# A change to a kernel

A Trainium2 kernel in Tile. Each change is traced through the code before it is run; then its result is given, and at the end why.

## The inputs

From the reference program:

~~~python
D_MODEL = 1024
BATCH = 1
SEQ = 512
DEPTH = 1
DEC_BATCH = 1
DEC_SEQ = 2048
PAST_LEN = 128
POOL_WINDOWS = (2, 4, 8, 16)
POOL_GROUPS = len(POOL_WINDOWS)
POOL_WIDTH = D_MODEL // 2
POOL_GROUP_DIM = POOL_WIDTH // POOL_GROUPS
N_HEADS = 8
QK_NOPE_DIM = 64
QK_ROPE_DIM = 32
QK_HEAD_DIM = QK_NOPE_DIM + QK_ROPE_DIM
V_HEAD_DIM = 64
Q_LORA_RANK = 256
KV_LORA_RANK = 128
ATTN_WIDTH = N_HEADS * V_HEAD_DIM
MIX_WIDTH = POOL_WIDTH + ATTN_WIDTH
IN_PROJ_WIDTH = POOL_WIDTH + Q_LORA_RANK + KV_LORA_RANK + QK_ROPE_DIM
Q_BLOCK = 128
ROPE_THETA = 10000.0
D_FF = 2816
CONV_WIDTH = 3
EPS = 1e-6
kernel_name = 'hymba_pool_mla_convffn_encoder'
_drawn_inputs = setup_inputs
def setup_inputs(seed: int = 0) -> dict:
    key = jax.random.key(seed)
    ks = jax.random.split(key, 20)
    f32 = jnp.float32
    def normal(k, shape, scale):
        return jax.random.normal(k, shape, f32) * scale
    def gain(k, shape):
        return 1.0 + 0.02 * jax.random.normal(k, shape, f32)
    return {
        'x_prompt': normal(ks[0], (BATCH, SEQ, D_MODEL), 1.0),
        'x_sample': normal(ks[1], (DEC_BATCH, DEC_SEQ, D_MODEL), 1.0),
        'norm_mix_g': gain(ks[2], (DEPTH, D_MODEL)),
        'w_in': normal(ks[3], (DEPTH, D_MODEL, IN_PROJ_WIDTH), D_MODEL ** -0.5),
        'q_norm_g': gain(ks[4], (DEPTH, Q_LORA_RANK)),
        'w_uq': normal(ks[5], (DEPTH, Q_LORA_RANK, N_HEADS * QK_HEAD_DIM), Q_LORA_RANK ** -0.5),
        'kv_norm_g': gain(ks[6], (DEPTH, KV_LORA_RANK)),
        'w_ukv': normal(ks[7], (DEPTH, KV_LORA_RANK, N_HEADS * (QK_NOPE_DIM + V_HEAD_DIM)), KV_LORA_RANK ** -0.5),
        'w_pool': normal(ks[8], (DEPTH, POOL_GROUPS, POOL_GROUP_DIM, POOL_GROUP_DIM), POOL_GROUP_DIM ** -0.5),
        'pool_scale': gain(ks[9], (DEPTH, POOL_WIDTH)),
        'w_out': normal(ks[10], (DEPTH, MIX_WIDTH, D_MODEL), MIX_WIDTH ** -0.5),
        'norm_ffn_g': gain(ks[11], (DEPTH, D_MODEL)),
        'w_up': normal(ks[12], (DEPTH, D_MODEL, 2 * D_FF), D_MODEL ** -0.5),
        'conv_w': normal(ks[13], (DEPTH, CONV_WIDTH, 2 * D_FF), CONV_WIDTH ** -0.5),
        'conv_b': normal(ks[14], (DEPTH, 2 * D_FF), 0.02),
        'w_down': normal(ks[15], (DEPTH, D_FF, D_MODEL), D_FF ** -0.5),
        'final_norm_g': gain(ks[16], (D_MODEL,)),
    }
def setup_inputs(seed=0):
    import zlib
    import numpy as np
    out = dict(_drawn_inputs(seed))
    spreads = {}
    factors = {'norm_mix_g': 4.712,
     'q_norm_g': 8.0,
     'kv_norm_g': 8.0,
     'pool_scale': 4.962,
     'norm_ffn_g': 13.149,
     'conv_b': 13.503,
     'final_norm_g': 8.164}
    for name, (base, spread) in spreads.items():
        noise = np.random.default_rng([zlib.crc32(name.encode()), seed]).standard_normal(out[name].shape)
        drawn = base * np.exp(spread * noise) if base else spread * noise
        out[name] = jnp.asarray(drawn.astype(out[name].dtype))
    for name, factor in factors.items():
        out[name] = (out[name] * factor).astype(out[name].dtype)
    return out
~~~

## The kernel

This version passes the check below. Parts that the changes do not touch are left out, as marked.

~~~python
import math
from contextlib import ExitStack
import numpy as np
import concourse.bass as bass
import concourse.tile as tile
from concourse import bass_isa, mybir
from concourse.masks import make_identity
from concourse._compat import with_exitstack
F16 = mybir.dt.float16
F32 = mybir.dt.float32
F32R = mybir.dt.float32r
I32 = mybir.dt.int32
AF = mybir.ActivationFunctionType
ALU = mybir.AluOpType
AX = mybir.AxisListType
PSUM = bass.MemoryType.PSUM
DRAM = bass.MemoryType.DRAM
P = 128
D = 1024
KT = D // P
POOL_W = 512
# ... lines 22 to 32 left out
HALO = 8
CT = 256
# ... lines 35 to 41 left out
def encoder(ctx, tc, ins, outs, seq_names=("x_prompt", "x_sample")):
# ... lines 43 to 52 left out
    NF = DFF // P
    cpool = ctx.enter_context(tc.tile_pool(name="const", bufs=1))
    dram = ctx.enter_context(tc.tile_pool(name="dram", bufs=1, space=DRAM))
    def tp(name, bufs, side="left", **kw):
# ... lines 57 to 59 left out
    ident = small([P, P], "ident")
    make_identity(nc, ident)
# ... lines 62 to 67 left out
    def pow2_scale(m, k, p=cpool, bufs=None):
# ... lines 69 to 79 left out
        dve.tensor_scalar(out=c.bitcast(I32), in0=c.bitcast(I32), scalar1=0x7F800000, scalar2=None,
# ... lines 81 to 99 left out
    def split(hi, lo, src, scale=1.0):
        splits((hi, lo, src, scale))
    def splits(*parts):
        for hi, _, src, scale in parts:
            if isinstance(scale, float):
                act.activation(hi, src, AF.Copy, scale=scale)
            else:
                act.activation(hi, src, AF.Identity, scale=scale)
        for hi, lo, src, scale in parts:
            if isinstance(scale, float) and scale == 1.0:
                dve.tensor_tensor(out=lo, in0=src, in1=hi, op=ALU.subtract)
            else:
                dve.scalar_tensor_tensor(out=lo, in0=src, scalar=scale, in1=hi, op0=ALU.mult, op1=ALU.subtract)
    def scale_in_place(src, scale):
        dve.tensor_scalar(out=src, in0=src, scalar1=scale, scalar2=None, op0=ALU.mult)
    def split_by_pool(hi, lo, src, scale):
        if scale is not None:
            scale_in_place(src, scale)
        act.activation(hi, src, AF.Copy)
        pool.tensor_tensor(out=lo, in0=src, in1=hi, op=ALU.subtract)
# ... lines 120 to 175 left out
    with tp("wA", 1) as wA, tp("pA", 2) as pA, tc.manual_schedule():
# ... lines 177 to 212 left out
        def norm_steps(p, src, name, xn, ssq, by_act=False):
# ... lines 214 to 217 left out
            if by_act:
                dve.tensor_scalar(out=r, in0=r, scalar1=1024.0, scalar2=None, op0=ALU.mult)
                for t in range(NT):
                    act.activation(xn[:, t, :], src[:, t, :], AF.Identity, scale=r[:, t:t + 1])
# ... lines 222 to 227 left out
        def norm_T(ps, xn, hT, name, kp, g0):
            tpt = ps.tile([P, 2, CT], F32, name=f"tp_{name}{kp}", tag="mm" if ps is psM else "tp")
            for j in range(2):
                k = 2 * kp + j
                for t in range(NT):
                    pe.transpose(tpt[:, j, t * P:(t + 1) * P], xn[:, t, k * P:(k + 1) * P], ident)
# ... lines 234 to 275 left out
        def amax(col, src, axis=AX.X, dst=None):
            d = am if dst is None else dst
            dve.tensor_reduce(d[:, col:col + 1], src, axis=axis, op=ALU.max, apply_absolute_value=True)
# ... lines 279 to 281 left out
        pe.transpose(gps[:, :23], grow, ident[:23, :23])
# ... lines 283 to 289 left out
        def w_lat_max(k):
            amax(k, w_lat_r[:, 2 * k:2 * k + 2, :], AX.XY, dst=amp)
        w_lat_max(0)
        for _ in rows:
# ... lines 294 to 302 left out
        sg, _ = pow2_scale(amr[:, 0:4], 0)
# ... lines 304 to 313 left out
        sw, _ = pow2_scale(amr[:, 4:5], 15)
# ... lines 315 to 325 left out
        for _ in steps:
# ... lines 327 to 329 left out
        amax(4, w_up_r[:, 0:2, :], AX.XY, dst=amp)
        for _ in rows:
            pass
        amax(5, w_up_r[:, 2:4, :], AX.XY, dst=amp)
# ... lines 334 to 343 left out
                    lp = psM.tile([P, 512], F32, name=f"lp_{ch['id']}{t}", tag="mm")[:, 0:LATW]
                else:
                    lp = psL.tile([P, LATW], F32, name=f"lp_{ch['id']}{t}", tag="lat")
# ... lines 347 to 357 left out
                    junk = pA.tile([P, D], F32, name=f"junkl_{ch['id']}{t}{j}", tag="junk", bufs=1)
# ... lines 359 to 362 left out
        def lat_norm(k):
# ... lines 364 to 370 left out
            for t in range(NT):
                lp = ch["lps"][t]
                act.activation(latn[:, t, 0:QL], lp[:, 0:QL], AF.Identity, scale=r2[:, 2 * t:2 * t + 1])
                act.activation(latn[:, t, QL:QL + KVL], lp[:, QL:QL + KVL], AF.Identity,
                               scale=r2[:, 2 * t + 1:2 * t + 2])
# ... lines 376 to 384 left out
            pool.tensor_tensor(out=krr[:, :, 0:16], in0=krr[:, :, 0:16], in1=kt_[:, :, 0:16], op=ALU.subtract)
            pool.tensor_tensor(out=krr[:, :, 16:32], in0=krr[:, :, 16:32], in1=kt_[:, :, 16:32], op=ALU.add)
            ch["krr"] = krr
        def split_up(a, b):
            for k in range(a, b):
                hi, lo = (w_in_s[:, k, i, 0:POOL_W] for i in range(2))
                if k % 2:
                    split_by_pool(hi, lo, w_up_r[:, k, :], None)
                else:
                    split(hi, lo, w_up_r[:, k, :], swu[:, 0:1])
# ... lines 395 to 398 left out
        for k in range(2, 4):
            amax(4 + k, w_up_r[:, 2 * k:2 * k + 2, :], AX.XY, dst=amp)
# ... lines 401 to 403 left out
        swu, _ = pow2_scale(amr[:, 5:6], 15)
# ... lines 405 to 408 left out
        for k in range(4):
            pe.transpose(cps[:, k, :], crow[:, k, :], ident[:2 * NF, :2 * NF])
# ... lines 411 to 427 left out
        def upool(k, m):
# ... lines 429 to 442 left out
            if j == 1:
                act.activation(u[:, 2 * mp:2 * mp + 2, HALO:HALO + CT], ups, AF.Copy, scale=pow2(-21))
        def lat_T(k, part):
            ch = chunks[k]
            id_, latn, s, a0 = ch["id"], ch["latn"], ch["s"], ch["a0"]
            if part == 0:
                ch["lT"] = pA2.tile([P, 3, 2, CT], F16, name=f"lT_{id_}", tag="lT", bufs=2)
            lT = ch["lT"]
            t_ = psA.tile([P, 2, CT], F32, name=f"tl_{id_}{part}", tag="tp")
            if part == 0:
                for j in range(2):
                    for t in range(NT):
                        pe.transpose(t_[:, j, t * P:(t + 1) * P], latn[:, t, j * P:(j + 1) * P], ident)
# ... lines 456 to 458 left out
            for t in range(NT):
                pe.transpose(t_[:, 0, t * P:(t + 1) * P], latn[:, t, QL:QL + KVL], ident)
                pe.transpose(t_[:RD, 1, t * P:(t + 1) * P], ch["krr"][:, t, :], ident)
# ... lines 462 to 464 left out
        def keys_values(k, part):
            ch = chunks[k]
            id_, lT, s, a0 = ch["id"], ch["lT"], ch["s"], ch["a0"]
            if part == 0:
# ... lines 469 to 485 left out
        def queries(k):
# ... lines 487 to 503 left out
            dve.tensor_tensor(out=qa, in0=qps, in1=ch["rc"][:, 0:1, :].to_broadcast([P, 2, CT]), op=ALU.mult)
# ... lines 505 to 514 left out
        def pool_sums(k, u, eng):
            ch = chunks[k]
            c, last, id_ = ch["c"], ch["last"], ch["id"]
            W = CT + 2 * HALO
            bufs_ = [pA2.tile([P, 4, W], F32, name=f"s{id_}_{j}", tag=f"s{j}", bufs=1) for j in range(2)]
            cur, lo, hi = u, 0, W
            for lev in range(4):
                nxt = bufs_[lev % 2]
                if lev == 0:
                    lo += 1
                    x, y = cur[:, lev:, lo - 1:hi - 1], cur[:, lev:, lo:hi]
                else:
                    d = 2 ** (lev - 1)
                    lo, hi = lo + d, hi - d
                    x, y = cur[:, lev:, lo - d:hi - d], cur[:, lev:, lo + d:hi + d]
                eng.tensor_tensor(out=nxt[:, lev:, lo:hi], in0=x, in1=y, op=ALU.add)
                cur = nxt
                yield
            mid = slice(HALO, HALO + CT)
# ... lines 534 to 541 left out
            for g, w in enumerate(WINDOWS):
                sm = bufs_[g % 2][:, g, mid]
                dve.scalar_tensor_tensor(out=sm, in0=sm, scalar=1.0 / w, in1=u[:, g, mid],
                                         op0=ALU.mult, op1=ALU.subtract)
                yield
            for j, a, tmp in es:
                dve.tensor_tensor(out=bufs_[j][:, j::2, HALO + a:2 * HALO + a], in0=tmp,
                                  in1=u[:, j::2, HALO + a:2 * HALO + a], op=ALU.subtract)
# ... lines 550 to 599 left out
        amax(6, w_ukv_r[:, :, 0, :], AX.XY)
        amax(7, w_ukv_r[:, :, 1, :], AX.XY)
        amax(8, uq_v[:, :, :, 0:ND], AX.XYZ)
        amax(9, uq_v[:, :, :, ND:QKD], AX.XYZ)
        amax(10, w_pl_r, AX.XY)
        all_max(6, 11)
        skv, _ = pow2_scale(amr[:, 6:8], 15)
        swk, swv = skv[:, 0:1], skv[:, 1:2]
        swp, _ = pow2_scale(amr[:, 10:11], 15)
# ... lines 609 to 613 left out
        swq, _ = pow2_scale(qm, 15)
# ... lines 615 to 623 left out
        def split_uq(k):
            src = uq_v[:, k]
            hi, lo = (w_uq_s[:, k, i, :] for i in range(2))
            split(v(hi, 0, 512, ND), v(lo, 0, 512, ND), src[:, :, 0:ND], swq[:, 0:1])
            splits(*((v(hi, c, c + P, HR), v(lo, c, c + P, HR), src[:, :, r:r + HR], swqb[:, 0:1])
# ... lines 629 to 717 left out
        lat_T(k, 1)
        keys_values(k - 1, 1)
        sums(4)
        sums()
        keys_values(k, 0)
        keys_values(k, 1)
        queries(k)
        mix()
        psA_cm.close()
    wC = out_ctx.enter_context(tp("wC", 1))
    w_o = wC.tile([P, 9, D], F32, name="w_o")
    iswo = wC.tile([P, 1], F32, name="iswo")
    f2 = wC.tile([P, 8], F32, name="f2")
    def w_o_part(m, part):
        return w_o[:, m, part * 512:part * 512 + 512].bitcast(F16)
    def prep_w_out(raw):
        am2 = raw.tile([P, 17], F32, name="am2", bufs=1)
        wo = ins["w_out"][0].rearrange("(k p) n -> p k n", p=P)
        for m in range(8):
            nc.sync.dma_start(w_o[:, m + 1, :], wo[:, m, :])
            yield
        for m in range(8):
            f = rho[:, m:m + 1] if m < 4 else ikv[:, 0:1]
            dve.tensor_copy(f2[:, m:m + 1], f)
            yield
            for hf in range(2):
                dve.tensor_reduce(am2[:, 2 * m + hf:2 * m + hf + 1], w_o[:, m + 1, hf * 512:hf * 512 + 512], axis=AX.X,
                                  op=ALU.max, apply_absolute_value=True)
                yield
            am_ = am2[:, 2 * m:2 * m + 2]
            dve.tensor_scalar(out=am_, in0=am_, scalar1=f2[:, m:m + 1], scalar2=None, op0=ALU.mult)
        dve.tensor_reduce(am2[:, 16:17], am2[:, 0:16], axis=AX.X, op=ALU.max, apply_absolute_value=True)
        yield
        amr2 = raw.tile([P, 1], F32, name="amr2", bufs=1)
        pool.partition_all_reduce(amr2, am2[:, 16:17], channels=P, reduce_op=bass_isa.ReduceOp.max)
        yield
        swo, swo_i = pow2_scale(amr2, 15)
        dve.tensor_copy(iswo, swo_i)
        dve.tensor_scalar(out=f2, in0=f2, scalar1=swo[:, 0:1], scalar2=None, op0=ALU.mult)
        yield
        for m in range(2):
            yield from split_w_out(m, 4)
    def split_w_out(m, n=2):
        w = D // n
        for j in range(n):
            c = slice(j * w, j * w + w)
            split(w_o_part(m, 0)[:, c], w_o_part(m, 1)[:, c], w_o[:, m + 1, c], f2[:, m:m + 1])
            yield
    pCa = out_ctx.enter_context(tp("pCa", 2))
    psS_cm = ExitStack()
    psS = psS_cm.enter_context(tp("psS", 6, space=PSUM))
    def c_load_m(k):
        if k >= NC:
            return
        ch = chunks[k]
        s, a0, id_ = ch["s"], ch["a0"], "C" + ch["id"]
        ch["ot"] = pCa.tile([P, NT, 512], F32, name=f"ot_{id_}", tag="ot")
        nc.sync.dma_start(ch["ot"], s["ma"][a0:a0 + CT, :].rearrange("(t p) c -> p t c", p=P))
        ch["mpt"] = pCa.tile([P, 2, 4, CT], F16, name=f"mpt_{id_}", tag="mpt")
        nc.sync.dma_start(ch["mpt"], s["mp"][:, :, :, a0:a0 + CT])
    def c_oT(k, mp, n=2, ps=None):
        if k >= NC:
            return
        ch = chunks[k]
        id_ = "C" + ch["id"]
        if mp == 0:
            ch["mat"] = pCa.tile([P, 2, 4, CT], F16, name=f"mat_{id_}", tag="mat")
        mat = ch["mat"]
        if ps is None:
            ps = psY.tile([P, 2, CT], F32, name=f"tpo_{id_}{mp}", tag="tp")
        m0 = mp * n
        for j in range(n):
            for t in range(NT):
                pe.transpose(ps[:, j, t * P:(t + 1) * P], ch["ot"][:, t, (m0 + j) * P:(m0 + j + 1) * P], ident)
        split(mat[:, 0, m0:m0 + n, :], mat[:, 1, m0:m0 + n, :], ps)
    def c_mm(ch, t, nn, m, ps):
        for i, (a, b) in enumerate(THREE):
            pe.matmul(ps, ch["mpt" if m < 4 else "mat"][:, a, m % 4, t * P:(t + 1) * P],
                      w_o_part(m, b)[:, nn * 512:(nn + 1) * 512],
                      start=m == 0 and i == 0, stop=m == 7 and i == 2)
# ... lines 798 to 807 stand in the diff
            nkt = S // P
            nq = min(2, nkt) if nkt <= 4 else 1
            w = nq * P
            assert nkt * w <= 2048
            n = 512 // w
            banks = [(t, min(t + n, nkt)) for t in range(0, nkt, n)]
            ne = min(3, len(banks))
            for h in range(H):
                for q0 in range(0, S, w):
                    units.append(dict(s=s, h=h, q0=q0, nq=nq, w=w, nkt=nkt, banks=banks, early=range(ne),
                                      late=range(ne, len(banks)), first=q0 == 0, st={}))
        heads = [(s, h) for s in seqs for h in range(H)]
        state = {}
        nbank = [0]
        def bank(name):
            nbank[0] += 1
            return (psS if nbank[0] % 7 else psT).tile([P, 512], F32, name=name, tag="st")
        def st_scores(i, b):
            u = units[i]
            s, h, w = u["s"], u["h"], u["w"]
            if u["first"] and b == 0:
                j = [x for x in range(len(heads)) if heads[x][0] is s and heads[x][1] == h][0]
                if j + 1 < len(heads) and j > 0:
                    load_head(*heads[j + 1])
            kt, qt = loaded[(s["base"], h)]
            st = u["st"][b] = bank(f"st_{i}_{b}")
            t0, t1 = u["banks"][b]
            for t in range(t0, t1):
                for n, (x, y) in enumerate(THREE):
                    pe.matmul(st[:, (t - t0) * w:(t - t0 + 1) * w], kt[:, x, t * P:(t + 1) * P],
                              qt[:, y, u["q0"]:u["q0"] + w], start=n == 0 and t == t0, stop=n == 2,
                              skip_group_check=True)
        def st_max(i, b):
            u = units[i]
# ... lines 842 to 863 stand in the diff
            return state["x", i]
        def st_T(i):
            u = units[i]
            xp = side_tile(i - 1)
            old = units[i - 1 - LAG]["nq"] if i > LAG else 1
            u["alone"] = u["nq"] > 1 or old > 1
            u["mrp"] = xp[:, 512 - u["w"]:] if u["alone"] else xp[:, 129:129 + P]
            xp = u["xp"] = xp[:, 512 - u["w"]:]
            for j in range(u["nq"]):
                pe.matmul(xp[:, j * P:(j + 1) * P], u["mx"][:, j * P:(j + 1) * P], ident, is_transpose=True,
                          start=u["alone"], stop=True, skip_group_check=True)
        def st_redT(i):
            u = units[i]
            nq = u["nq"]
# ... lines 878 to 905 stand in the diff
        def st_exp(i, b):
            u = units[i]
            if b == 0:
                u["pf"] = pB.tile([P, 2048], F32, name=f"pf_{i}", tag="pf")
            c = cols(u, b)
            act.activation(u["pf"][:, c], u["st"][b][:, :c.stop - c.start], AF.Exp, bias=ln_shift[:, 0:1],
                           scale=cs[:, 0:1])
        def st_hi(i, b):
            u = units[i]
            if "ph" not in u:
# ... lines 916 to 924 stand in the diff
            c = cols(u, b)
            pool.tensor_tensor(out=u["pl"][:, c], in0=u["pf"][:, c], in1=u["ph"][:, c], op=ALU.subtract)
        def st_pv(i, part):
            u = units[i]
            s, h, nq, nkt, w = u["s"], u["h"], u["nq"], u["nkt"], u["w"]
            if part == 0:
                op = side_tile(i + LAG) if units[min(i + LAG + 1, NU - 1)]["nq"] == 1 else bank(f"op_{i}")
                u["op"] = op[:, :2 * 129].rearrange("p (j c) -> p j c", j=2)
            op = u["op"]
            k0 = s["base"] // P
            jobs = [(j, t) for j in range(nq) for t in range(nkt)]
            n = len(jobs)
            parts = PARTS if nq == 1 else PARTS2
            for j, t in jobs[parts[part] * n // 16:parts[part + 1] * n // 16]:
                c0 = t * w + j * P
                pe.matmul(op[:, j, 0:129], u["ph"][:, c0:c0 + P], V[:, k0 + t, h, 0:129], start=t == 0, stop=False)
                pe.matmul(op[:, j, 64:129], u["pl"][:, c0:c0 + P], V[:, k0 + t, h, 64:129], start=False,
                          stop=t == nkt - 1)
        def st_out(i):
            u = units[i]
            s, h, nq, op = u["s"], u["h"], u["nq"], u["op"]
            qi = u["q0"] // P
            grp = qi // 4
            key = ("t", s["base"], h, grp)
            if key not in state:
                state[key] = pB.tile([P, 4, VW], F32, name=f"t_{i}", tag="tacc")
            tt = state[key]
            act.activation(tt[:, qi % 4:qi % 4 + nq, 0:129], op[:, 0:nq, 0:129], AF.Copy)
            if (qi + nq) % 4 == 0 or (qi + nq) * P == s["S"]:
                n = qi % 4 + nq
                pool.tensor_tensor(out=tt[:, :n, 64:128], in0=tt[:, :n, 64:128], in1=tt[:, :n, 0:64], op=ALU.add)
        def st_out2(i):
            u = units[i]
            s, h, nq = u["s"], u["h"], u["nq"]
            qi = u["q0"] // P
            grp = qi // 4
            tt = state["t", s["base"], h, grp]
            if (qi + nq) % 4 == 0 or (qi + nq) * P == s["S"]:
                n = qi % 4 + nq
                ri = pB.tile([P, 4], F32, name=f"ri_{i}", tag="ri")
                dve.reciprocal(ri[:, :n], tt[:, :n, 128])
                okey = ("o", s["base"], h // 2, grp)
                if h % 2 == 0:
                    state[okey] = pB.tile([P, 4, P], F32, name=f"o_{i}", tag="opair", bufs=5)
                ot = state[okey]
                b0 = (h % 2) * 64
                dve.tensor_tensor(out=ot[:, :n, b0:b0 + 64], in0=tt[:, :n, 64:128],
                                   in1=ri[:, :n].rearrange("p (n o) -> p n o", o=1).to_broadcast([P, n, 64]), op=ALU.mult)
                if h % 2 == 1:
                    r0 = grp * 512
                    nc.sync.dma_start(s["ma"][r0:r0 + n * P, (h // 2) * P:(h // 2 + 1) * P]
                                      .rearrange("(t p) c -> p t c", p=P), ot[:, :n, :])
# ... lines 977 to 983 stand in the diff
            for nn in range(2):
                if (t, nn) not in ps_first:
                    ps_first[t, nn] = psS.tile([P, 512], F32, name=f"ps_C0{t}{nn}", tag="st")
                c_mm(chunks[0], t, nn, m, ps_first[t, nn])
        def run(fn, k, *a):
            if 0 <= k < NU:
                fn(k, *a)
        def some(fn, k, bs):
            if 0 <= k < NU:
                for b in bs:
                    if b < len(units[k]["banks"]):
                        fn(k, b)
# ... lines 996 to 1001 stand in the diff
            L=lambda i: some(st_scores, i + 1, [3]),
            a=lambda i: some(st_scores, i + 2, [0]),
            b=lambda i: some(st_scores, i + 2, [1]),
            c=lambda i: some(st_scores, i + 2, [2]),
            t=lambda i: some(st_scores, i + 3, [0]),
# ... lines 1007 to 1022 stand in the diff
            l1=lambda i: some(st_lo, i, [1]),
            l2=lambda i: some(st_lo, i, [2]),
            l3=lambda i: some(st_lo, i, [3]),
            T=lambda i: run(st_T, i + 1),
            d=lambda i: run(st_redT, i + 1),
# ... lines 1028 to 1037 stand in the diff
                step[x](i)
            if i >= NU // 4 and i % 4 in (0, 1):
                next(prep, None)
            if i == NU - 8:
                for _ in prep:
                    pass
                c_load_m(0)
                c_load_m(1)
        todo = [(0, 0), (0, 1), (1, 0), (1, 1), (0, 2), (1, 2), (0, 3), (1, 3)]
        for i in range(NU, NU + LAG):
            for part in range(3):
                run(st_pv, i - LAG, part)
            run(st_out2, i - LAG - 1)
            run(st_out, i - LAG)
            m = i - NU
            if m == 1:
                for mp in range(2):
                    c_oT(0, mp, 2, psS.tile([P, 512], F32, name=f"tpo_C0{mp}", tag="st")
                         .rearrange("p (m t) -> p m t", m=2))
            if m == LAG - 1:
                st_out2(NU - 1)
            for x in range(3 * m + 2, 3 * m + 5):
                list(split_w_out(x))
            for t, m in todo[:4]:
                c_mm2(t, m)
            del todo[:4]
    mix_ctx.close()
    blocks = ffn_blocks(seqs)
    ups, downs = [x[0] for x in blocks], [x[1] for x in blocks]
    CMAX = 512
    BMAX = max(sum(n for _, _, n in b) for b in downs)
    NCH = max(len(b) for b in ups + downs)
    NTM = CMAX // P
    PIECES = [(p0, min(8, NF - p0)) for p0 in range(0, NF, 8)]
    w_up = ins["w_up"][0].rearrange("(k p) f -> p k f", p=P)
    w_dn = ins["w_down"][0].rearrange("(f p) d -> p f d", p=P)
    ffn_ctx = ExitStack()
    pW = ffn_ctx.enter_context(tp("pW", 3, "right"))
    pE = ffn_ctx.enter_context(tp("pE", 2, "right"))
    pH = ffn_ctx.enter_context(tp("pH", NCH, "right"))
    psY = ffn_ctx.enter_context(tp("psY", 2, "right", space=PSUM))
    sF = pE.tile([P, 2 * NF], F32, name="sF", bufs=1)
    sD = pE.tile([P, KT], F32, name="sD", bufs=1)
    isD = pE.tile([P, KT], F32, name="isD", bufs=1)
    invG = pE.tile([P, NF], F32, name="invG", bufs=1)
    i2 = pE.tile([P, 1], F32, name="i2", bufs=1)
    for s in seqs:
        if s["S"] > CMAX:
            s["ue"] = pE.tile([P, 2 * NF], F32, name=f"ue_{s['name']}", bufs=1)
    cw = ctab[:, 0:3, :]
    G_ = [None]
    h2, nxt = [], []
    def load_h2(bi, ci):
        if ci >= len(ups[bi]):
            return
        s, a, n = ups[bi][ci]
        last = a + n == s["S"]
        hi = a + n + (not last)
        t = pH.tile([P, 2 * KT, CMAX], F16, name=f"h2_{bi}_{ci}", tag="hy")
        m = -(-(hi - a) // 16) * 16
        a0 = min(a, s["S"] - m)
        for k in (0, KT):
            nc.sync.dma_start_transpose(t[:, k:k + KT, 0:m], s["h2"][a0:a0 + m, k * P:(k + KT) * P])
        h2.append((t.rearrange("p (k r) t -> p k r t", r=2)[:, :, :, a - a0:hi - a0], hi - a, a == 0, last))
    def h2_ready(ci, k):
        if ci >= len(ups[0]):
            return False
        s, a, n = ups[0][ci]
        return (s["base"] + min(a + n, s["S"] - 1)) // CT <= k
    def load_up(bi, f):
        raws = []
        for side in range(2):
            col = f + side * NF
            wr = pW.tile([P, KT, P], F32, name=f"wr_{bi}_{f}_{side}", tag="wr")
            nc.sync.dma_start(wr, w_up[:, :, col * P:(col + 1) * P])
            raws.append(wr)
        return raws
    sF2 = sF.rearrange("p (s f) -> p s f", s=2)
    cw2 = cw.rearrange("p k (s f) -> p k s f", s=2)
    def prep_up(bi, f, raws, ws):
        if bi == 0:
            am = pE.tile([P, 2], F32, name=f"wam_{f}", tag="wam")
            for side, wr in enumerate(raws):
                dve.tensor_reduce(am[:, side:side + 1], wr, axis=AX.XY, op=ALU.max, apply_absolute_value=True)
            ar = pE.tile([P, 2], F32, name=f"war_{f}", tag="war")
            pool.partition_all_reduce(ar, am, channels=P, reduce_op=bass_isa.ReduceOp.max)
            yield
            sc, inv = pow2_scale(ar, 15, p=pE)
            dve.tensor_copy(sF2[:, :, f], sc)
            for side in range(2):
                c = cw2[:, :, side, f:f + 1]
                dve.tensor_scalar(out=c, in0=c, scalar1=inv[:, side:side + 1], scalar2=None, op0=ALU.mult)
        for side, wr in enumerate(raws):
            col = f + side * NF
# ... lines 1132 to 1135 left out
    def up_chunk(bi, f, ci, ws, h2, gm, hook=None):
# ... lines 1137 to 1139 left out
        for side in range(2):
# ... lines 1141 to 1152 left out
            act.activation(c[:, :n], ps[:, :n], AF.Identity, scale=cw[:, 1, col:col + 1], bias=ctab[:, 3, col:col + 1])
# ... lines 1154 to 1168 left out
        dve.tensor_reduce(gm[:, ci:ci + 1], gf[:, :n], axis=AX.X, op=ALU.max, apply_absolute_value=True)
        return gf
    def up_scale(bi, f, gm):
        gmx = pE.tile([P, 1], F32, name=f"gmx_{bi}_{f}", tag="gmx")
        dve.tensor_reduce(gmx, gm[:, :len(ups[bi])], axis=AX.X, op=ALU.max)
# ... lines 1174 to 1184 left out
    def g_scale(bi, nm, f0, f1, rr):
        imx = pE.tile([P, 1], F32, name=f"imx{nm}_{bi}", tag="imx")
        dve.tensor_reduce(imx, invG[:, f0:f1], axis=AX.X, op=ALU.max)
# ... lines 1188 to 1200 left out
    def max_down(d, raws):
        am = pE.tile([P, 4], F32, name=f"dam_{d}", tag="dam")
        for pi, (p0, pn) in enumerate(PIECES):
            dve.tensor_reduce(am[:, pi:pi + 1], raws[pi][:, :pn, :], axis=AX.XY, op=ALU.max, apply_absolute_value=True)
        am1 = pE.tile([P, 1], F32, name=f"dam1_{d}", tag="dam1")
        dve.tensor_reduce(am1, am[:, :len(PIECES)], axis=AX.X, op=ALU.max)
# ... lines 1207 to 1224 left out
    def down_mm(bi, d, ci, w, f0, f1, acc, hooks=()):
        s, a, n = downs[bi][ci]
        o = sum(x[2] for x in downs[bi][:ci])
        for f in range(f0, f1):
            part = int(f == NF - 1)
            if f in (0, NF - 1):
                acc[part] = psU_[0].tile([P, 512], F32, name=f"dn{part}_{bi}_{d}_{ci}", tag="u")
            if f in hooks:
                run_post()
            for x, y in THREE:
                pe.matmul(acc[part][:, :n], w[f // 8][:, f % 8, x, :], G_[0][:, f, y, o:o + n],
                          start=f in (0, NF - 1) and (x, y) == (0, 0), stop=f >= NF - 2 and (x, y) == (1, 0))
    def down_sum(bi, d, ci, acc, ysc):
        n = downs[bi][ci][2]
        yt = pE.tile([P, CMAX], F32, name=f"yt_{bi}_{d}_{ci}", tag="c0")
        act.activation(yt[:, :n], acc[0][:, :n], AF.Identity, scale=ysc[0][:, 0:1])
# ... lines 1241 to 1243 left out
    def down_post(bi, d, ci, yt, ys, ssq):
        nt = downs[bi][ci][2] // P
        yp = psY.tile([P, 4, P], F32, name=f"yp_{bi}_{d}_{ci}", tag="tp")
        for t in range(nt):
            pe.transpose(yp[:, t, :], yt[:, t * P:(t + 1) * P], ident)
# ... lines 1249 to 1256 left out
    def gained(y, d, eng):
        g = fng[:, d * P:(d + 1) * P].rearrange("p (o c) -> p o c", o=1).to_broadcast([P, y.shape[1], P])
# ... lines 1259 to 1266 left out
    def final_norm(bi, ci, ys, ssq):
# ... lines 1268 to 1271 left out
        dve.tensor_reduce(sq[:, :nt], ssq[ci][:, :nt, :], axis=AX.X, op=ALU.add)
# ... lines 1273 to 1275 left out
        parts = 2 if end else 1
        w = D // parts
        for t in range(nt):
            for j in range(parts):
                c = slice(j * w, j * w + w)
                y = ys[ci][:, t, c]
                if t % 2:
                    act.activation(y, y, AF.Identity, scale=r[:, t:t + 1])
# ... lines 1284 to 1287 left out
    with tp("pC", 2) as pC, tc.manual_schedule():
# ... lines 1289 to 1300 left out
        def c_add(ch, t, ps):
            xt = ch["xt"]
            for nn in range(2):
                c = slice(nn * 512, (nn + 1) * 512)
                dve.scalar_tensor_tensor(out=xt[:, t, c], in0=ps[t, nn], scalar=iswo[:, 0:1], in1=xt[:, t, c],
                                         op0=ALU.mult, op1=ALU.add)
        def c_norm(k):
# ... lines 1308 to 1317 left out
            for t in range(NT):
# ... lines 1319 to 1321 left out
                act.activation(rows[:, t, :, 0, :], x, AF.Copy)
                pool.tensor_tensor(out=rows[:, t, :, 1, :], in0=x, in1=rows[:, t, :, 0, :], op=ALU.subtract)
                nc.sync.dma_start(s["h2"][a0 + t * P:a0 + (t + 1) * P, :], rows[:, t].rearrange("p k r c -> p (k r c)"))
        gB = pC.tile([P, D], F32, name="gB", bufs=1)
        nc.scalar.dma_start(gB, ins["norm_ffn_g"].to_broadcast([P, D]))
        c_load(0)
        c_load(1)
        for k in range(NC):
# ... lines 1330 to 1340 left out
            else:
                pss = {(t, nn): psS.tile([P, 512], F32, name=f"ps_C{k}{t}{nn}", tag="st")
# ... lines 1343 to 1372 left out
    with tp("pG", 1) as pG, tc.manual_schedule():
        G_[0] = pG.tile([P, NF, 2, BMAX], F16, name="G")
        fng = pG.tile([P, D], F32, name="fng")
        nc.scalar.dma_start(fng, ins["final_norm_g"].rearrange("(o d) -> o d", o=1).to_broadcast([P, D]))
# ... lines 1377 to 1379 left out
        for bi, (up, dn) in enumerate(blocks):
            nb = len(up)
            rr = pE.tile([P, NF], F32, name=f"rr_{bi}", tag="rr")
            for f in range(NF):
# ... lines 1384 to 1395 left out
                for ci in range(len(gfs), nb):
# ... lines 1397 to 1404 left out
                    if ci == 0:
                        imA = g_scale(bi, "A", 0, NF - 1, rr)
# ... lines 1407 to 1432 left out
            for d in range(KT):
                w, dws = dws, []
                ysc = []
                for nm, im in (("A", imA), ("B", imB)):
# ... lines 1437 to 1442 left out
                elif bi + 1 < len(blocks):
# ... lines 1444 to 1447 left out
                for ci in range(nb):
# ... lines 1449 to 1454 left out
                    elif d == 0 and ci == 1:
# ... lines 1456 to 1476 left out
                    if not mids:
                        if more:
                            split_down(bi, d + 1, raws, rr, 8, min(16, NF), dws)
                        elif bi + 1 < len(blocks):
# ... lines 1481 to 1502 left out
def shape_constants(S):
# ... lines 1504 to 1507 left out
    row = np.concatenate([cos, sin], axis=1).reshape(S // P, P, RD).transpose(1, 0, 2)
    col = np.stack([np.tile(cos.T, (H, 1)), np.tile(sin.T, (H, 1))], axis=1) * np.float32(2.0 ** -20)
# ... lines 1510 to 1534 left out
~~~

## The check

Each version is built for the chip and then run in the instruction-level simulator with its race detector on. The run must end, and the outputs must be finite and agree with the reference within bounds. A version can fail by a data race, a semaphore race, a deadlock, NaN or inf, wrong values, a read of memory that it has not written, or a refusal by the build. The simulator fills memory that was never written with NaN and refuses most reads of bytes that still belong to an earlier tile. Tile gives a tile its slot at its first write; tiles of one tag take their slots in the order in which the code first writes them, while other ready work may be reordered; a deadlock over slots is found when the kernel is built. The race detector takes semaphore waits and drains, with what follows from them, as order. Queue order serves between TensorE's matmuls and transposes, except in the row-tile case below; on another engine it does not order a compute instruction's write after an earlier compute instruction's read, whatever the distance. It also counts as data races, when nothing orders them, two engines on one PSUM bank and 32-partition quadrant, reads included; two matmuls from different row tiles of one tiling mode into one bank and quadrant; and two Pool instructions in which different Q7 cores both read or both write the same 16 partitions, the cores being counted from each operand's start partition. A wait on an engine's compute instruction covers its earlier compute instructions. Most reads of SBUF or PSUM bytes last written under another tensor's name are refused, padding included.

## Change 1, to the kernel above

~~~diff
--- before.py
+++ after.py
@@ -798,10 +798,12 @@
     with tp("pB", 2) as pB, tp("psX", 1, "right", space=PSUM) as psX, \
          tp("psT", 1, "right", space=PSUM) as psT, tc.manual_schedule():
         kq[1] = pB
-        ones_f = pB.tile([2, 256], F32, name="ones_f", tag="mr2")
+        ones_f = pB.tile([P, 256], F32, name="ones_f", tag="mr2")
         dve.memset(ones_f, 1.0)
-        ones2 = pB.tile([2, P], F32R, name="ones2", bufs=1)
+        ones2 = pB.tile([P, P], F32R, name="ones2", bufs=1)
         dve.tensor_copy(ones2, ones_f[:, 0:P])
+        p3 = pB.tile([P, 2, 4, 32], F32, name="p3", bufs=1)
+        dve.memset(p3, 0.0)
         units = []
         for s in seqs:
             S = s["S"]
@@ -842,22 +844,22 @@
             w = u["w"]
             t0, t1 = u["banks"][b]
             st = u["st"][b]
-            if b and t1 - t0 == 2:
+            if t1 - t0 == 4:
+                if b == 0:
+                    u["mx4"] = pB.tile([P, 4, P], F32, name=f"mx4_{i}", tag="mx4")
+                dve.tensor_reduce(u["mx4"][:, b, :], st.rearrange("p (t q) -> p q t", q=w), axis=AX.X, op=ALU.max)
+            elif b:
                 for t in range(2):
                     dve.tensor_tensor(out=u["mx"][:, :w], in0=st[:, t * w:(t + 1) * w], in1=u["mx"][:, :w], op=ALU.max)
             else:
-                mx = pB.tile([P, 256], F32, name=f"mx_{i}_{b}", tag="mx", bufs=5)
-                dve.tensor_reduce(mx[:, :w], st[:, :(t1 - t0) * w].rearrange("p (t q) -> p q t", q=w), axis=AX.X,
+                u["mx"] = pB.tile([P, 256], F32, name=f"mx_{i}", tag="mx")
+                dve.tensor_reduce(u["mx"][:, :w], st[:, :(t1 - t0) * w].rearrange("p (t q) -> p q t", q=w), axis=AX.X,
                                   op=ALU.max)
-                u["mx", b] = mx
-                if b == 0:
-                    u["mx"] = mx
-        def st_max2(i, b):
+        def st_fold(i):
             u = units[i]
-            w = u["w"]
-            t0, t1 = u["banks"][b]
-            if t1 - t0 != 2:
-                dve.tensor_tensor(out=u["mx"][:, :w], in0=u["mx", b][:, :w], in1=u["mx"][:, :w], op=ALU.max)
+            if len(u["banks"]) == 4:
+                u["mx"] = pB.tile([P, 256], F32, name=f"mx_{i}", tag="mx")
+                dve.tensor_reduce(u["mx"][:, 0:P], u["mx4"].rearrange("p b q -> p q b"), axis=AX.X, op=ALU.max)
         def side_tile(i):
             if ("x", i) not in state:
                 state["x", i] = psX.tile([P, 512], F32, name=f"x_{i}", tag="x")
@@ -878,28 +880,31 @@
             mc = pB.tile([P, 2], F32, name=f"mc_{i}", tag="mc")
             m = mc[:, 0:nq]
             dve.tensor_reduce(m, u["xp"][:, :nq * P].rearrange("p (j k) -> p j k", j=nq), axis=AX.X, op=ALU.max)
-            p3 = pB.tile([P, 2, 2], F32, name=f"p3_{i}", tag="p3")
-            dve.tensor_scalar(out=p3[:, 0, 0:nq].bitcast(I32), in0=m.bitcast(I32), scalar1=-4096, scalar2=None,
+            hi, lo = p3[:, 0:nq, :, 0], p3[:, 0:nq, :, 1]
+            mb = m.rearrange("p (j o) -> p j o", o=1).to_broadcast([P, nq, 4])
+            dve.tensor_scalar(out=hi.bitcast(I32), in0=mb.bitcast(I32), scalar1=-4096, scalar2=None,
                               op0=ALU.bitwise_and)
-            dve.tensor_tensor(out=p3[:, 1, 0:nq], in0=m, in1=p3[:, 0, 0:nq], op=ALU.subtract)
-            u["p3"] = p3
+            for j in range(nq):
+                dve.tensor_scalar(out=lo[:, j], in0=mb[:, j], scalar1=p3[:, j, 0, 0:1], scalar2=None,
+                                  op0=ALU.subtract)
         def st_rep(i):
             u = units[i]
             nq, w = u["nq"], u["w"]
             for j in range(nq):
-                pe.matmul(u["mrp"][0:2, j * P:(j + 1) * P], u["p3"][:, :, j], ident, is_transpose=True,
-                          start=u["alone"], stop=True, skip_group_check=True)
-            mr = pB.tile([2, 256], F32R, name=f"mr2_{i}", tag="mr2")
-            act.activation(mr[:, :w], u["mrp"][0:2, :w], AF.Copy, scale=-1.0)
+                pe.matmul(u["mrp"][:, j * P:(j + 1) * P], p3[:, j].rearrange("p a b -> p (a b)"), ident,
+                          is_transpose=True, start=u["alone"], stop=True, skip_group_check=True)
+            mr = pB.tile([P, 256], F32R, name=f"mr2_{i}", tag="mr2")
+            act.activation(mr[:, :w], u["mrp"][:, :w], AF.Copy, scale=-1.0)
             u["mr"] = mr
         def st_r1(i, b):
             u = units[i]
             w = u["w"]
             t0, t1 = u["banks"][b]
             n = t1 - t0
-            pe.matmul(u["st"][b][:, :n * w].rearrange("p (t q) -> p t q", q=w), ones2,
-                      u["mr"][:, :w].rearrange("p (o q) -> p o q", o=1).to_broadcast([2, n, w]), start=False,
-                      stop=True, skip_group_check=True)
+            r = slice(32 * b, 32 * b + 2)
+            pe.matmul(u["st"][b][:, :n * w].rearrange("p (t q) -> p t q", q=w), ones2[r, :],
+                      u["mr"][r, :w].rearrange("p (o q) -> p o q", o=1).to_broadcast([2, n, w]), start=False,
+                      stop=True, skip_group_check=True, tile_position=(32 * b, 0))
         def cols(u, b):
             t0, t1 = u["banks"][b]
             return slice(t0 * u["w"], t1 * u["w"])
@@ -916,9 +921,11 @@
                 u["ph"] = pB.tile([P, 2048], F16, name=f"ph_{i}", tag="ph", bufs=3)
                 u["pl"] = pB.tile([P, 2048], F16, name=f"pl_{i}", tag="pl", bufs=3)
             c = cols(u, b)
-            if b in (1, 3):
+            if b == 2 and len(u["banks"]) == 4:
+                c = slice(c.start, cols(u, 3).stop)
+            if b in (1, 2):
                 dve.tensor_copy(u["ph"][:, c], u["pf"][:, c])
-            else:
+            elif b == 0:
                 act.activation(u["ph"][:, c], u["pf"][:, c], AF.Copy)
         def st_lo(i, b):
             u = units[i]
@@ -977,7 +984,7 @@
         NU = len(units)
         prep = prep_w_out(pB)
         LAG = 2
-        PARTS = [0, 5, 13, 16]
+        PARTS = [0, 10, 16, 16]
         PARTS2 = [0, 0, 8, 16]
         ps_first = {}
         def c_mm2(t, m):
@@ -996,6 +1003,8 @@
         step = dict(
             r=lambda i: some(st_r1, i, range(4)),
             e=lambda i: some(st_exp, i, range(4)),
+            e0=lambda i: some(st_exp, i, range(3)),
+            e1=lambda i: some(st_exp, i, [3]),
             A=lambda i: run(st_pv, i - LAG, 0),
             P=lambda i: run(st_pv, i - LAG, 1),
             p=lambda i: run(st_pv, i - LAG, 2),
@@ -1007,16 +1016,12 @@
             u=lambda i: some(st_scores, i + 3, [1]),
             v=lambda i: some(st_max, i + 3, [0]),
             w=lambda i: some(st_max, i + 3, [1]),
-            W=lambda i: some(st_max2, i + 3, [1]),
             M=lambda i: some(st_max, i + 1, [3]),
             x=lambda i: some(st_max, i + 2, [0]),
             y=lambda i: some(st_max, i + 2, [1]),
             z=lambda i: some(st_max, i + 2, [2]),
-            N=lambda i: some(st_max2, i + 1, [3]),
-            Y=lambda i: some(st_max2, i + 2, [1]),
-            Z=lambda i: some(st_max2, i + 2, [2]),
+            N=lambda i: run(st_fold, i + 1),
             f=lambda i: some(st_hi, i, [1]),
-            g=lambda i: some(st_hi, i, [3]),
             h=lambda i: some(st_hi, i, [0]),
             i=lambda i: some(st_hi, i, [2]),
             l0=lambda i: some(st_lo, i, [0]),
@@ -1028,10 +1033,10 @@
             R=lambda i: run(st_rep, i + 1),
             o=lambda i: run(st_out, i - LAG),
             q=lambda i: run(st_out2, i - LAG - 1))
-        START = ["a b x y Y", "a b T d t x u y Y R", "r e T d t R x y Y u f l1 h l0",
-                 "r e T d t R x y Y u f l1 h l0", "r e T d A P p R x y Y f l1 h l0 o q"]
-        ORDER2 = "r e T d a b x R f l1 y Y h A P p q o l0 c z Z"
-        ORDER = "r e A L M P N f a T d l1 h i b g p R x y c l0 l2 l3 o z Y q Z"
+        START = ["a b x y", "a b T d t x u y R", "r e T d t R x y u f l1 h l0",
+                 "r e T d t R x y u f l1 h l0", "r e T d A P p R x y f l1 h l0 o q"]
+        ORDER2 = "r e T d a b x R f l1 y h A P p q o l0 c z"
+        ORDER = "r e0 A L M N P o e1 a T d f l1 b R i c h l0 l2 l3 x y z q"
         for i in range(-2, NU):
             whole = units[min(max(i, 0) + 1, NU - 1)]["nq"] == 1
             for x in (START[i + 2] if i + 2 < len(START) else ORDER if whole else ORDER2).split():
~~~

### Trace

1. Hunks in order.
 - Setup: `ones_f` and `ones2` grow from 2 to 128 partitions. A single `p3` [P,2,4,32] is zeroed once and replaces a per-unit `p3` of tag `p3`.
 - `st_max`: four-tile banks reduce into a new `mx4` (tag `mx4`, 2 slots). `mx` drops from 5 buffers to 2. `st_max2` goes and `st_fold` comes.
 - `st_redT`, `st_rep`, `st_r1`: hi/lo are copied at 4 strides of 32, the transpose output is 128 partitions, and r1 for bank b uses rows 32b and 32b+1 with `tile_position=(32 * b, 0)`.
 - `st_hi`: banks 2 and 3 are joined into one vector copy.
 - `PARTS` becomes [0, 10, 16, 16]; `PARTS2` stays [0, 0, 8, 16].
 - Step table: `e0`, `e1` are added, `N` becomes the fold, `W`, `Y`, `Z`, `g` go. START, ORDER2 and ORDER are rewritten.

2. `p3` and its transpose. `p3[:, j].rearrange("p a b -> p (a b)")` is [128,128]. Element 32a holds hi and 32a+1 holds lo; the other 30 of each 32 are zero from `dve.memset(p3, 0.0)`. The output row 32b is therefore hi and 32b+1 is lo, all 128 rows are written, and `act.activation(mr[:, :w], u["mrp"][:, :w], ...)` reads only written rows. For `nq == 1` slot j=1 is not read. The single `p3` is rewritten by `st_redT` of the next unit, after `st_rep` in program order, and Tile places the wait. This closes on the memset and the 4-wide broadcast.

3. Does `st_r1` collide between row tiles? For a 4-bank unit, b=0..3 use rows 0, 32, 64, 96, and each writes its own `u["st"][b]`, a separate [P,512] tile of one bank. No two r1 matmuls of one unit share a bank. The score matmuls of the same bank come earlier, and the r1 needs `mr`, which depends on the vector maxima over every bank of that unit, so semaphores order them. The operand `ones2[r, :]` starts in the same row group as `u["mr"][r, :w]`, and `ones2` is written over all 128 partitions by `dve.tensor_copy(ones2, ones_f[:, 0:P])`. No conflict arises here.

4. Written-bits for the wider `mrp`. In steady state (nq=1) `start=u["alone"]` is False and columns 129:257 of the side tile are written by transposes. The PSUM page of the Trainium skill says that a first-flag matmul clears the bits of the whole bank over the quadrants it writes. Step `A` opens `op[:, 0, 0:129]` with `start=t == 0` over 128 partitions, before `T` and `R` of the same trip. So columns 129:257 have clear bits in all four quadrants and the transpose overwrites. Harmless.

5. Do the `st` slots suffice in new ORDER? At the start of trip i, unit i holds 4 banks and unit i+1 holds 3, seven in all. `e0` frees i's banks 0, 1, 2; `L` takes the first, `a` and `b` the next two. `e1` frees bank 3 before `c`. Each reader precedes the new writer in program order. `mx4` of i+1 is last read in `N`, before `x` of i+2 writes; `mx` of i+1 is made in `N` and read in `T` of that trip. In ORDER2 and START at most unit i+1 and unit i+2 hold `mx`, two slots. No cycle is visible.

6. `st_hi`. In ORDER, `f` copies bank 1, `i` copies columns of banks 2 and 3 after `e1`, `h` copies bank 0; `l2` and `l3` follow. Two-bank units get only `f` and `h`. All of `ph` is covered.

7. Now the PV parts. For nq=1, n=16 jobs: part 0 does 0..10, part 1 does 10..16, part 2 none. New ORDER is "r e0 A L M N P o e1 a T d f l1 b R i c h l0 l2 l3 x y z q"; the token `p` is gone, which is right for nq=1. Which units reach ORDER, though? The choice is `whole = units[min(max(i, 0) + 1, NU - 1)]["nq"] == 1`, but the PV steps act on unit i - LAG, two behind.

8. Units by hand. The START strings issue only banks 0 and 1 (`a b t u`), which fits two-bank units first, the order of `seq_names`. The S=512 sequence has nkt=4, nq=2, w=256, two banks, two units per head, so units 0..15. The S=2048 sequence has nkt=16, nq=1, so units 16..143. ORDER2 serves i=3..14. At i=15, `units[16]["nq"] == 1`, so ORDER is used, and PV acts on unit 13, with nq=2. At i=16 and 17 it acts on units 14 and 15, also nq=2.

9. Unit 13 at i=15. `parts = PARTS if nq == 1 else PARTS2` gives [0, 0, 8, 16]. The jobs are 8: (0,0)..(0,3),(1,0)..(1,3). Part 0 covers `jobs[0:0]`, part 1 covers `jobs[0:4]`, all j=0. Part 2 would cover `jobs[4:8]`, all j=1, and is reached only through `p=lambda i: run(st_pv, i - LAG, 2)`. ORDER has no `p`. ORDER before the change had it, between `g` and `R`. Is there any later call? The tail loop runs parts 0..2 only for units NU-2 and NU-1. So j=1 of units 13, 14 and 15 is never computed.

10. What reads it? `o` runs `st_out(13)`: `act.activation(tt[:, qi % 4:qi % 4 + nq, 0:129], op[:, 0:nq, 0:129], AF.Copy)` with nq=2. Since `units[16]["nq"] == 1`, `op` is `side_tile(15)`, columns 0:258. Up to this point in trip 15, only `P` has written tile `x_15`, at columns 0:129; `T` comes after `o`. The read of columns 129:258 touches bytes that no instruction wrote under `x_15`. They are either never-written fill or bytes of earlier tiles in that bank. The simulator refuses such a read; there is nothing timing-dependent in it.

11. Remaining places. SBUF: `mx4` adds 2 x 2 KiB, `mx` gives back 3 KiB, and `p3` adds 1 KiB; growth is about 2 KiB and the total cannot be formed. The `lo` scalar `p3[:, j, 0, 0:1]` is a [P,1] fp32 operand written just before by the `hi` op. The `mb.bitcast(I32)` on a broadcast view keeps a 4-byte element; the Trainium skill does not say how the builder treats it.

12. Weighing. The row-tiled correction looks sound. The certain fault is the dropped `p` at the change from two-block units to one-block units: unit 13's second query block is never accumulated, and `st_out` reads its PSUM columns regardless. Wrong values or NaN would only be consequences of that read. Forecast: the run stops at a read of unwritten or foreign bytes in the side tile.

Verdict before the run: it reads memory that it has not written, or goes out of bounds (chance of passing: 4 in 100).

### Result

The version read memory that it had not written, or went out of bounds.

~~~text
RuntimeError: Attempt to read data for psum tensor x_15_5296 (id: 257) accessed memory that's potentially conflicting with
  - qps_s7n1_4201 (line 492, id: 190)
  - x_14_5200 (line 865, id: 252)
~~~

## Trying a fix

Steps 8 to 10 found this fault. The refused tensor x_15_5296 is `side_tile(15)`, read by `st_out(13)` over two 129-column blocks while `P` filled only the first. The owners named, x_14_5200 and qps_s7n1_4201, are earlier tiles on those bytes. `ORDER` must issue part 2 before `o`.

~~~diff
--- before.py
+++ after.py
@@ -1037,5 +1037,5 @@
                  "r e T d t R x y u f l1 h l0", "r e T d A P p R x y f l1 h l0 o q"]
         ORDER2 = "r e T d a b x R f l1 y h A P p q o l0 c z"
-        ORDER = "r e0 A L M N P o e1 a T d f l1 b R i c h l0 l2 l3 x y z q"
+        ORDER = "r e0 A L M N P p o e1 a T d f l1 b R i c h l0 l2 l3 x y z q"
         for i in range(-2, NU):
             whole = units[min(max(i, 0) + 1, NU - 1)]["nq"] == 1
~~~

Parts 1 and 2 give units 13, 14 and 15 jobs 0 to 8 before `o`, so both query blocks are written. For nq=1, `PARTS` makes part 2 empty. `T` and `R` with start True follow the finished sums, and the bank() sequence is unchanged. What remains is a fault hidden behind the stop, such as the first four-bank units using row tiles 64 and 96; the slot count and row-tile order look sound. Chance of passing: 85 in 100.

The patched version passed the check.

The pass confirms that the refused read is gone and that no second fault lay behind it in the simulator; the patched version was not run on a chip. The patch cures the fault, and part 2 stays empty for nq=1. The cause says "`ORDER` must issue part 2 before `o`", but that is one repair: the code shows another place, `PARTS2 = [0, 0, 8, 16]`, whose cut could put all eight jobs in parts 0 and 1, which `ORDER` issues before `o`. The new hunks were not tested singly.

## Why change 1 failed

The rule comes from the check and the message: most reads of SBUF or PSUM bytes last written under another tensor's name are refused, as the read in `st_out` was. Every part of a unit's PV sum therefore has to be issued before `st_out` copies it, under the job cut of the unit served, not of the unit that picks the string. Before the change `ORDER` held `p` ahead of `o`, which protected units 13, 14 and 15.

A chip would be harmed too (not run): by the code, the second query block of units 13, 14 and 15 is never accumulated, and stale PSUM goes on to the output.

The trace in hindsight. Steps 7 to 10 decided it and hold: the lag between choosing `ORDER` and serving PV, units 13 to 15, the cut of 8 jobs, and the read of columns 129:258 of `x_15`. Recounted: 16 two-block units, then 128, so NU is 144.

Step 10 left open whether the bytes were never written or belonged to earlier tiles; the message names earlier tiles. Step 11's doubt over `mb.bitcast(I32)` and the uncounted SBUF total are settled as far as the build: the version built and ran to this read. Steps 2 to 6 on `p3`, the row tiles, the written bits, the `st` slots and `st_hi` fit the pass of the patched version, which keeps those lines, in the simulator only. No second fault was named.

To carry over. When a stage is removed from a software-pipelined order string, work out which unit that stage serves at each of the first trips that use the string. Check that unit's own job split, since a lagged stage may still serve the previous kind of unit.
